# A change to a kernel

A Trainium2 kernel in raw Bass. Each change is traced through the code before it is run; then its result is given, and at the end why.

## The inputs

From the reference program:

~~~python
D_MODEL = 1024
BATCH = 1
SEQ = 256
DEPTH = 2
DEC_BATCH = 1
DEC_SEQ = 32
PAST_LEN = 256
CHUNK = 64
MIX_W = 256
N_BRANCH = 4
NORM_EPS = 1e-6
A_HEADS = 4
A_HEAD = 64
A_DECAY_LORA = 32
A_AAA_LORA = 32
A_GATE_LORA = 64
A_GN_EPS = 64e-5
A_SIZES = (MIX_W, MIX_W, MIX_W, A_DECAY_LORA, A_AAA_LORA, A_GATE_LORA)
A_PROJ = sum(A_SIZES)
B_HEADS = 4
B_HEAD = 64
B_IDX_HEADS = 4
B_IDX_DIM = 32
B_TOPK = 256
B_QBLOCK = 128
B_SIZES = (B_HEADS * B_HEAD, B_HEAD, B_HEAD, B_IDX_HEADS * B_IDX_DIM, B_IDX_DIM, B_IDX_HEADS)
B_PROJ = sum(B_SIZES)
C_GROUPS = 4
C_GROUP_W = MIX_W // C_GROUPS
C_WINDOWS = (2, 4, 8, 16)
C_STATE = max(C_WINDOWS) - 1
D_HEADS = 4
D_KV_HEADS = 2
D_GROUP = D_HEADS // D_KV_HEADS
D_HEAD = 64
WINDOW = 128
D_SIZES = (D_HEADS * D_HEAD, D_KV_HEADS * D_HEAD, D_KV_HEADS * D_HEAD)
D_PROJ = sum(D_SIZES)
GATE_PROJ = N_BRANCH * D_MODEL
TOP_SIZES = (A_PROJ, B_PROJ, MIX_W, D_PROJ, GATE_PROJ)
P_IN = sum(TOP_SIZES)
REL_BUCKETS = 32
REL_MAX_DIST = 128
~~~

The reference program's inputs, by name, type and shape:

~~~text
x_prompt: float32 [1, 256, 1024]
x_sample: float32 [1, 32, 1024]
state_a_shift: float32 [2, 1, 1, 896]
state_a_wkv: float32 [2, 1, 4, 64, 64]
cache_b_k: float32 [2, 1, 256, 64]
cache_b_v: float32 [2, 1, 256, 64]
cache_b_idx: float32 [2, 1, 256, 32]
state_c_pool: float32 [2, 1, 15, 256]
cache_d_k: float32 [2, 1, 128, 2, 64]
cache_d_v: float32 [2, 1, 128, 2, 64]
norm_mix: float32 [2, 1024]
w_in: float32 [2, 1024, 6308]
a_mu: float32 [2, 896]
a_w0: float32 [2, 256]
a_w2: float32 [2, 32, 256]
a_a0: float32 [2, 256]
a_a2: float32 [2, 32, 256]
a_g2: float32 [2, 64, 256]
a_kk: float32 [2, 4, 64]
a_ka: float32 [2, 4, 64]
a_rk: float32 [2, 4, 64]
a_ln_w: float32 [2, 4, 64]
a_ln_b: float32 [2, 4, 64]
b_qn: float32 [2, 64]
b_kn: float32 [2, 64]
c_w: float32 [2, 4, 64, 64]
c_scale: float32 [2, 256]
d_qn: float32 [2, 64]
d_kn: float32 [2, 64]
d_sink: float32 [2, 4]
rel_bias: float32 [32, 8]
w_branch: float32 [2, 4, 256, 1024]
w_out: float32 [2, 1024, 1024]
norm_ffn: float32 [2, 1024]
f_gate: float32 [1, 1024, 2816]
f_up: float32 [1, 1024, 2816]
f_down: float32 [1, 2816, 1024]
router: float32 [1, 1024, 8]
e_gate: float32 [1, 8, 1024, 3584]
e_up: float32 [1, 8, 1024, 3584]
e_down: float32 [1, 8, 3584, 1024]
~~~

## The kernel

This version passes the check below. Parts that the changes do not touch are left out, as marked.

~~~python
from contextlib import ExitStack
import numpy as np
import concourse.bass as bass
from concourse import mybir
F32 = mybir.dt.float32
I32 = mybir.dt.int32
U32 = mybir.dt.uint32
ALU = mybir.AluOpType
ACT = mybir.ActivationFunctionType
AXX = mybir.AxisListType.X
P = 128
D = 1024
KD = D // P
TP, TS = 256, 32
T = TP + TS
# ... lines 16 to 18 left out
CST = 15
CHUNK = 64
BLK = [(0, 128), (128, 128), (256, 32)]
# ... lines 22 to 28 left out
SEL_P, SEL_S = 64, 72
EPS = 1e-6
GN_EPS = 64e-5
INV_SQRT_E = float(np.exp(-0.5))
BANNED = -3.0e38
TAKEN = -3.4e38
TAKEN_LINE = -3.2e38
ZC = CST + TP + CST + TS
CP0, CS0 = CST, CST + TP + CST
JW = 512
RELW = 640
# ... lines 40 to 50 left out
for _name, _n in (("ident", 128), ("mean_d", 128), ("sum64", 128), ("twice", 128), ("four", 128),
                  ("upper", 256), ("lower", 128), ("half", 2), ("adm", 384), ("win", 384),
# ... lines 53 to 56 left out
SHEETS = [("in", t) for t in range(18)] + [("gate", 0, d) for d in range(KD)]
for _i in (2, 3, 1):
    for _half in range(2):
        SHEETS += [("branch", _i, _half)] + [("gate", _i, d) for d in range(4 * _half, 4 * _half + 4)]
# ... lines 61 to 66 stand in the diff
    def __call__(self, name, k=1):
        self.n[name] = self.n.get(name, 0) + k
        return self.n[name]
def build(nc, a, o):
    with ExitStack() as ctx:
# ... lines 72 to 82 left out
        ps = ctx.enter_context(nc.psum_tensor("ps", [P, 8, 512], F32))
        rel_row_dram = nc.dram_tensor("rel_row", [8, RELW], F32, kind="Internal")
# ... lines 85 to 135 left out
        T_rel = v3(table, 8, JW)
        vbc3 = v3(vbc, 2, 64)
        t288 = rt_[:, :]
        sig2 = v3(lw_, 2, T)
# ... lines 140 to 144 left out
        def c_(name, n=None, rows=P, off=0):
            a0 = CC[name] + off
            return const[0:rows, a0:a0 + n]
# ... lines 148 to 159 left out
        at_ = cut((("lg", 1152), ("bm", 1152), ("PT", 1024), ("work", 288), ("kdup", T), ("kirep", T), ("vB", 192),
                   ("vD", 384), ("wi", 12), ("m8", 8), ("rstd", 6 * T)))
        po = cut((("pa", 2 * ZC), ("pb", 2 * ZC)))
        ff = cut((("sg", 2 * T), ("hT", 2 * T), ("h_tm", 3 * D), ("G", 3 * CAP), ("Gw", 3 * CAP), ("Sel", T)))
# ... lines 164 to 177 left out
        lg = at_("lg").rearrange("p (h k) -> p h k", h=4)
        bm = at_("bm").rearrange("p (h k) -> p h k", h=4)
        PT = at_("PT").rearrange("p (b h q) -> p b h q", b=2, h=4)
        PTs = at_("PT")[:, 0:384].rearrange("p (b h q) -> p b h q", b=3, h=4)
        work = at_("work")
        kdup, kirep = at_("kdup"), at_("kirep")
        vB = at_("vB").rearrange("p (b v) -> p b v", b=3)
        vD = at_("vD").rearrange("p (b v) -> p b v", b=3)
# ... lines 186 to 191 stand in the diff
        hT = ff("hT").rearrange("p (b t) -> p b t", b=2)
        h_tm = ff("h_tm").rearrange("p (b d) -> p b d", b=3)
        hg = ga_[:, 0:KD * CAP].rearrange("p (k c) -> p k c", k=KD)
        yE = ga_[:, KD * CAP:KD * CAP + D]
# ... lines 196 to 210 left out
        def _(sp):
# ... lines 212 to 252 left out
        def _(pool):
# ... lines 254 to 257 left out
            pool.dma_start(work[0:32, 0:8], a["rel_bias"]).then_inc(s["rel_in"], 16)
            pool.dma_start(arena[0:32, 1152:1152 + RELW], a["bucket"]).then_inc(s["rel_in"], 16)
            for l in range(L):
# ... lines 261 to 287 left out
                pool.wait_ge(s["S_up"], 5 * (l + 1))
# ... lines 289 to 295 left out
        def _(pe):
# ... lines 297 to 299 left out
            def sheet(l, key):
                return slot[:, (44 * l + SHEET_AT[key] // 3) % RING, SHEET_AT[key] % 3, :]
            def take(l, key):
                if SHEET_AT[key] % 3 == 0:
                    pe.wait_ge(*ring_full_at(44 * l + SHEET_AT[key] // 3))
            def free_upto(first, l, k):
                to_mix = MIX - RING if l == L - 1 else MIX
                done = min(k // 3, to_mix) if freed[0] < to_mix else k // 3
                if done > freed[0]:
                    first.then_inc(s["mix_free" if freed[0] < to_mix else "chunk_free"], done - freed[0])
                    freed[0] = done
# ... lines 311 to 315 left out
            def col_tile(l, key, bank, signal, keep=0, h_waits=False):
                take(l, key)
                w = sheet(l, key).rearrange("p (k c) -> p k c", k=KD)
                src = m if key[0] == "out" else h
                for k in range(KD):
                    if h_waits:
                        pe.wait_ge(s["h_made"], n("h_made"))
                    i = mm(ps[:, bank, 0:T], w[:, k, :], src[:, k], start=(k == 0), stop=(k == KD - 1))
                    if k == 0:
                        free_upto(i, l, SHEET_AT[key] - keep)
                i.then_inc(s[signal], 1)
            def in_tiles(l, t0, t1):
                for t in range(t0, t1):
                    if t >= 2:
                        pe.wait_ge(s["in_made"], 18 * l + t - 1)
                    col_tile(l, ("in", t), t % 2, "in_full", h_waits=(t == 0))
# ... lines 332 to 337 left out
                    col_tile(l, ("gate", 0, d), d % 2, "ga_full")
# ... lines 339 to 365 left out
            def attn_prep():
                pe.wait_ge(s["qk_made"], n("qk_made"))
                pe.wait_ge(s["y_2_made"], n("y_2_made"))
                mm(ps[:, 2, 0:T], c_("twice", 128, 64), zq[0:64, 2], start=True, stop=True)
                mm(ps[:, 3, 0:T], c_("four", 128, 32), zk[0:32], start=True, stop=True)
                for b, (t0, nt) in enumerate(BLK):
                    for q, src in enumerate((zq[:, 2], zv, zk)):
                        i = nc.tensor.transpose(ps[0:nt, 4 + q, 128 * b:128 * b + 128], src[:, t0:t0 + nt], ident)
                i.then_inc(s["prep_full"], 1)
                pe.wait_ge(s["prep_made"], n("prep_made", 2))
            def flip_table():
                pe.wait_ge(s["table_in"], 16 * 8)
                for hh in range(8):
                    if hh >= 4:
                        pe.wait_ge(s["flip_made"], hh - 3)
                    mm(ps[:, 2 + hh % 4, :], c_("flip", 128), T_rel[:, hh, :], start=True, stop=True) \
                        .then_inc(s["flip_full"], 1)
                pe.wait_ge(s["flip_made"], 8)
            def index_scores(b):
                t0, nt = BLK[b]
                nk = (128, 256, 288)[b]
                for hh in range(4):
                    r = slice(32 * hh, 32 * hh + 32)
                    q = zi[r, t0:t0 + nt]
                    if b < 2:
                        i = mm(ps[0:nt, 2 + hh, 0:nk], q, kirep[r, 0:nk], start=True, stop=True)
                    else:
# ... lines 393 to 399 stand in the diff
                for hh in range(4):
                    j, par = hh // 2, hh % 2
                    r = slice(64 * par, 64 * par + 64)
                    q = zq[r, j + (0 if kind == "B" else 3), t0:t0 + nt]
                    k = kdup[r] if kind == "B" else zq[r, 5]
                    kc = kbc[r, :] if kind == "B" else dkc[r, :]
                    if b < 2:
                        i = mm(ps[0:nt, 2 + hh, 0:nk], q, k[:, 0:nk], start=True, stop=True)
                    else:
                        w = 256 if kind == "B" else 128
# ... lines 410 to 428 stand in the diff
                    for kb, (k0, nk) in enumerate(kbs):
                        new = b < 2 or kb == len(kbs) - 1
                        if kind == "B":
                            v = vB[0:nk, kb if b < 2 else 2] if new else vbc3[:, kb]
                        else:
                            v = (vD[0:nk, kb if b < 2 else 2] if new else dvc[:, :])[:, 64 * par:64 * par + 64]
# ... lines 435 to 467 stand in the diff
                nch = nt // cs
                levels = 5 if cs == 64 else 4
                for bank, lhs in ((2, bt), (4, kt)):
                    for hh in range(4):
                        j, r = hh // 2, slice(64 * (hh % 2), 64 * (hh % 2) + 64)
                        i = mm(ps[0:nt, bank + hh % 2, 2 * nt * j:2 * nt * j + 2 * nt].rearrange("p (c t) -> p c t", c=2),
                               lhs[r, j, tk], AR[r, j, :, tk], start=True, stop=True)
                    i.then_inc(s["wBK_full"], 1)
                for hh in range(4):
# ... lines 477 to 482 stand in the diff
                        for j in range(2):
# ... lines 484 to 489 stand in the diff
                    i = mm(ps[0:nt, 7, 64 * hh:64 * hh + 64], KM[0:nt, hh, 0, 0:nt], TV[0:nt, 64 * hh:64 * hh + 64],
                           start=True, stop=True)
                i.then_inc(s["akv_full"], 1)
                def square(lv):
                    if lv < levels:
# ... lines 495 to 499 left out
                               start=True, stop=True)
# ... lines 501 to 506 stand in the diff
                    for hh in range(4):
                        i = mm(ps[0:nt, 6, nt * hh:nt * hh + nt], LM[0:nt, hh, 0:nt], Pm[0:nt, hh, 0:nt],
                               start=True, stop=True)
                    i.then_inc(s["PX_full"], 1)
# ... lines 511 to 522 stand in the diff
                    for par in range(2):
                        mm(ps[64 * par:64 * par + 64, 3, oc], GH[0:nt, 0, 2 * j + par, :], BM[0:nt, 2 * j + par, 1, 0:nt],
# ... lines 525 to 530 stand in the diff
                        i = mm(ps[:, 4, 256 * c + 128 * j:256 * c + 128 * j + 128],
# ... lines 532 to 542 stand in the diff
                        mm(ps[:, 5, jc], TBK[0:nt, 0, jc], GM[0:nt, c, 1, 2 * j:2 * j + 2, :].rearrange("p h k -> p (h k)"),
                           start=True, stop=False)
# ... lines 545 to 550 stand in the diff
                        hh = 2 * j + par
# ... lines 552 to 554 left out
                    for c in range(nch):
                        si = 2 * b + c if b < 2 else 5
# ... lines 557 to 564 stand in the diff
                w1 = slot[:, nring % RING, 1, :].rearrange("p (k c) -> p k c", k=KD)
                for w, out in ((w0, banks[0]), (w1, banks[1])):
                    for k in range(KD):
                        if h_waits and w is w0:
# ... lines 569 to 685 left out
            def rel_rows():
                pe.wait_ge(s["rel_in"], 32)
                mm(ps[0:8, 2, 0:512], work[0:32, 0:8], arena[0:32, 1152:1664], start=True, stop=True)
                mm(ps[0:8, 3, 0:128], work[0:32, 0:8], arena[0:32, 1664:1792], start=True, stop=True) \
# ... lines 690 to 692 left out
            for l in range(L):
# ... lines 694 to 714 left out
                gates_a(l, 4, 8)
# ... lines 716 to 736 stand in the diff
                norm_mean(6)
# ... lines 738 to 742 left out
        def _(act):
# ... lines 744 to 751 left out
            def in_tiles(l):
                dest = [za[:, t] for t in range(7)] + [zq[:, 0], zq[:, 1], zq[:, 2], zi, zk, None, None, zq[:, 3],
                                                      zq[:, 4], zq[:, 5], zv]
                for t in range(18):
                    act.wait_ge(s["in_full"], n("in_full"))
                    if dest[t] is not None:
# ... lines 758 to 770 left out
                fn(rstd, zq, ACT.Square).then_inc(s["qk_sq"], 1)
            def lora_in():
                act.wait_ge(s["zs_made"], n("zs_made"))
                fn(t1[0:32, 0], zs[0:32, 6], ACT.Tanh)
                fn(t1[64:128, 0], zs[64:128, 6], ACT.Sigmoid).then_inc(s["lora_made"], 1)
            def lora_out():
                act.wait_ge(s["lora_full"], n("lora_full"))
                act.wait_ge(s["layer_in"], n("layer_in", 16 * 12))
                for j in range(2):
                    fn(log_w[:, j], ps[:, 2 + j, 0:T], ACT.Sigmoid, bias=pv_("a_w0", j))
                    fn(rate[:, j], ps[:, 4 + j, 0:T], ACT.Sigmoid, bias=pv_("a_a0", j))
# ... lines 782 to 784 left out
            def gates_a(d0, d1):
                for d in range(d0, d1):
                    act.wait_ge(s["ga_full"], n("ga_full"))
                    fn(gate_a[:, d], ps[:, d % 2, 0:T], ACT.Sigmoid).then_inc(s["ga_made"], 1)
# ... lines 789 to 791 left out
            def decays():
                act.wait_ge(s["logs_made"], n("logs_made"))
                fn(W, logsum, ACT.Exp)
                fn(Winv, logsum, ACT.Exp, scale=-1.0)
                fn(log_w, log_w, ACT.Exp).then_inc(s["w_made"], 1)
            def qk_root():
                act.wait_ge(s["qk_read"], n("qk_read"))
                fn(rstd, rstd, ACT.Sqrt).then_inc(s["qk_rt"], 1)
# ... lines 800 to 805 left out
            def index_relu(b):
# ... lines 807 to 813 stand in the diff
                nk = (128, 256, 288 if kind == "B" else 160)[b]
                act.wait_ge(s["lg_made"], n("lg_made"))
                if kind == "D":
                    fn(es[0:nt], es[0:nt], ACT.Exp)
                for hh in range(4):
                    i = fn(lg[0:nt, hh, 0:nk], lg[0:nt, hh, 0:nk], ACT.Exp, bias=nm[0:nt, hh:hh + 1],
                           accum_out=sm[0:nt, hh:hh + 1])
                i.then_inc(s["exp_made"], 1)
            def turn_out(kind, b):
                t0, nt = BLK[b]
                act.wait_ge(s["pt_full"], n("pt_full"))
                if b < 2:
                    for kb in range(b + 1):
                        i = fn(PT[:, kb], ps[:, 6 + kb, :].rearrange("p (h q) -> p h q", h=4), ACT.Copy)
                else:
                    full = 2 if kind == "B" else 1
# ... lines 830 to 846 stand in the diff
                act.wait_ge(s["wT_full"], n("wT_full"))
                fn(AV[0:nt, :, 0, :], ps[0:nt, 2, 0:256].rearrange("p (h k) -> p h k", h=4), ACT.Copy)
                fn(TV[0:nt], ps[0:nt, 2, 256:512], ACT.Copy)
                for c in range(nch):
                    if nch == 2:
                        fn(Vm[0:nt, c], ps[0:nt, 2, 256:512], ACT.Copy, scale=c_("half", 1, nt, c))
                    else:
                        fn(Vm[0:nt, c], ps[0:nt, 2, 256:512], ACT.Copy)
                fn(TBK[0:nt], ps[0:nt, 3, :].rearrange("p (c k) -> p c k", c=2), ACT.Copy).then_inc(s["T_up"], 1)
                act.wait_ge(s["akv_full"], n("akv_full"))
                fn(AV[0:nt, :, 1, :], ps[0:nt, 7, 0:256].rearrange("p (h k) -> p h k", h=4), ACT.Copy) \
                    .then_inc(s["akv_up"], 1)
                for lv in range(1, levels):
# ... lines 860 to 870 stand in the diff
            def head_norm():
# ... lines 872 to 880 left out
            def experts():
                for b, (t0, nt) in enumerate(BLK):
# ... lines 883 to 898 left out
                def expert(it, first, last):
# ... lines 900 to 913 left out
                    if not last:
# ... lines 915 to 924 left out
            for l in range(L):
# ... lines 926 to 936 left out
                if l == 0:
# ... lines 938 to 953 stand in the diff
        @block.vector
        def _(dve):
# ... lines 956 to 958 left out
            def then(ins):
                steps[0] += 1
                ins.then_inc(s["dve_step"], 1)
                dve.wait_ge(s["dve_step"], steps[0])
            def norm(gain, bank):
                dve.wait_ge(s["ms_full"], n("ms_full"))
                v.tensor_scalar(t288, ps[:, bank, 0:T], EPS, None, ALU.add).then_inc(s["ms_eps"], 1)
# ... lines 966 to 970 left out
            def time_shift(l):
# ... lines 972 to 974 left out
                for k, t in enumerate((TP - 1, T - 1)):
# ... lines 976 to 979 left out
                then(v.tensor_tensor(zs[:, :, TP:TP + 1], shift[:, :].unsqueeze(2), za[:, :, TP:TP + 1], ALU.subtract))
# ... lines 981 to 1014 left out
            def qk_norm():
                dve.wait_ge(s["qk_full"], n("qk_full"))
                v.tensor_scalar(rstd, ps[:, 2:8, 0:T], 1.0 / HD, EPS, ALU.mult, ALU.add).then_inc(s["qk_read"], 1)
                dve.wait_ge(s["qk_rt"], n("qk_rt"))
                then(v.reciprocal(rstd, rstd))
                for t, gain in enumerate(("b_qn", "b_qn", "b_kn", "d_qn", "d_qn", "d_kn")):
                    r1 = 64 if t == 2 else P
# ... lines 1022 to 1024 left out
            def pooling(l):
# ... lines 1026 to 1030 left out
                then(v.tensor_tensor(pa[:, :, 1:ZC], zc[:, :, 1:ZC], zc[:, :, 0:ZC - 1], ALU.add))
                then(v.tensor_tensor(pb[:, :, 3:ZC], pa[:, :, 3:ZC], pa[:, :, 1:ZC - 2], ALU.add))
                then(v.tensor_tensor(pa[:, 1, 7:ZC], pb[:, 1, 7:ZC], pb[:, 1, 3:ZC - 4], ALU.add))
                then(v.tensor_tensor(pb[hi, 1, 15:ZC], pa[hi, 1, 15:ZC], pa[hi, 1, 7:ZC - 8], ALU.add))
                for r, buf in ((lo, pa), (hi, pb)):
                    first = buf[r, :, CST:CST + 16]
                    i = v.tensor_tensor(first, first, const[r, CC["cnt"]:CC["cnt"] + 32].rearrange("p (j t) -> p j t", j=2),
# ... lines 1038 to 1050 left out
            def prep():
                dve.wait_ge(s["prep_full"], n("prep_full"))
                zk3 = ps[:, 6, 0:384].rearrange("p (b k) -> p b k", b=3)
                v.tensor_copy(vD[:, 0:2], ps[:, 5, 0:256].rearrange("p (b k) -> p b k", b=2))
                v.tensor_copy(vD[0:TS, 2], ps[0:TS, 5, 256:384])
# ... lines 1056 to 1091 stand in the diff
                then(v.tensor_reduce(mx[0:nt], z, AXX, ALU.max))
                if kind == "D":
                    then(v.tensor_tensor(mx[0:nt], mx[0:nt], sink[0:nt, :], ALU.max))
                    then(v.tensor_scalar(nm[0:nt], mx[0:nt], -1.0, None, ALU.mult))
                    v.tensor_tensor(es[0:nt], sink[0:nt, :], nm[0:nt], ALU.add).then_inc(s["lg_made"], 1)
                else:
                    v.tensor_scalar(nm[0:nt], mx[0:nt], -1.0, None, ALU.mult).then_inc(s["lg_made"], 1)
            def probs(kind, b):
                t0, nt = BLK[b]
                nk = (128, 256, 288 if kind == "B" else 160)[b]
                dve.wait_ge(s["exp_made"], n("exp_made"))
                if kind == "D":
                    then(v.tensor_tensor(sm[0:nt], sm[0:nt], es[0:nt], ALU.add))
# ... lines 1105 to 1110 stand in the diff
                    dve.wait_ge(s["br_full"], n("br_full"))
                    if br == 0:
                        g, bank = gate_a[:, d], d % 2
                    else:
                        dve.wait_ge(s["sig_made"], n("sig_made"))
                        g, bank = sig2[:, k % 2], 1
                    if br == 2:
                        v.tensor_tensor(m[:, d], g, ps[:, bank, 0:T], ALU.mult).then_inc(s["merged"], 1)
# ... lines 1119 to 1125 stand in the diff
                levels = 5 if nch == 2 else 4
                upper = const[0:nt, CC["upper"]:CC["upper"] + 256].rearrange("p (c t) -> p c t", c=2)[:, :, 0:nt]
                upper4 = upper.unsqueeze(1).to_broadcast([nt, 2, 2, nt])
                for bank, dst, signal in ((2, BM, "BM_made"), (4, KM, "dve_step")):
                    dve.wait_ge(s["wBK_full"], n("wBK_full"))
                    for par in range(2):
                        i = v.tensor_tensor(dst[0:nt, par::2, :, 0:nt],
                                            ps[0:nt, bank + par, 0:4 * nt].rearrange("p (j c t) -> p j c t", j=2, c=2),
# ... lines 1134 to 1140 left out
                for par in range(2):
                    v.tensor_tensor(LM[0:nt, par::2, 0:nt], ps[0:nt, 6 + par, 0:2 * nt].rearrange("p (j t) -> p j t", j=2),
                                    c_("lower", nt, nt).unsqueeze(1).to_broadcast([nt, 2, nt]), ALU.mult)
                v.tensor_tensor(Pm[0:nt, :, 0:nt], BM[0:nt, :, 0, 0:nt],
                                ident[0:nt, 0:nt].unsqueeze(1).to_broadcast([nt, 4, nt]), ALU.add).then_inc(s["P_up"], 1)
                n("P_up")
                for lv in range(1, levels + 1):
# ... lines 1148 to 1150 left out
                    dve.wait_ge(s["PX_full"], n("PX_full"))
                    v.tensor_tensor(Pm[0:nt, :, 0:nt], Pm[0:nt, :, 0:nt],
# ... lines 1153 to 1158 stand in the diff
                        i = v.tensor_scalar(GM[0:nt, c], GH[0:nt], c_("half", 1, nt, c), None, ALU.mult)
# ... lines 1160 to 1165 stand in the diff
                                ident.unsqueeze(1).to_broadcast([P, 2 * nch, P]), ALU.add).then_inc(s["AT_up"], 1)
                for c in range(nch):
                    so = 2 * b + c + 1 if b < 2 else 6
                    te = t0 + cs * (c + 1) - 1
                    dve.wait_ge(s["S_full"], n("S_full"))
                    for j in range(2):
# ... lines 1172 to 1177 stand in the diff
                dve.wait_ge(s["var_full"], n("var_full"))
                v.tensor_scalar(kk, ps[:, 4:6, 0:T], 1.0 / HD, GN_EPS, ALU.mult, ALU.add).then_inc(s["var_eps"], 1)
# ... lines 1180 to 1182 left out
                for j in range(2):
                    i = v.tensor_scalar(oT[:, j], oT[:, j], pv_("a_ln_w", j), pv_("a_ln_b", j), ALU.mult, ALU.add)
                then(i)
                then(v.tensor_tensor(oT, oT, bonus, ALU.add))
                v.tensor_tensor(oT, oT, gate_g, ALU.mult).then_inc(s["y_0_made"], 1)
            def add_out():
                for d in range(KD):
                    dve.wait_ge(s["out_full"], n("out_full"))
                    v.tensor_tensor(x[:, d], x[:, d], ps[:, d % 2, 0:T], ALU.add).then_inc(s["out_added"], 1)
            def dense():
# ... lines 1193 to 1195 left out
                def add(c, first):
                    for d in range(KD):
                        dve.wait_ge(s["down_full"], KD * c + d + 1)
                        if not first:
                            dve.wait_ge(s["ffn_added"], KD * c + d - KD + 1)
                        v.tensor_tensor(x[:, d], x[:, d], ps[:, 4 + d % 4, 0:T], ALU.add).then_inc(s["ffn_added"], 1)
                mult(0, 0)
                mult(1, 1)
                add(0, True)
# ... lines 1205 to 1260 left out
            def experts():
# ... lines 1262 to 1278 left out
                def add_result(before):
                    for d in range(KD):
                        dve.wait_ge(s["sc_full"], KD * before + d + 1)
                        v.tensor_tensor(x[:, d], x[:, d], ps[:, 2 + d % 2, 0:T], ALU.add).then_inc(s["moe_added"], 1)
# ... lines 1283 to 1303 left out
                with dve.Fori(0, passes) as p:
# ... lines 1305 to 1315 left out
                    for b, (t0, nt) in enumerate(BLK):
                        i = v.tensor_scalar(rpos[0:nt, b], rpos[0:nt, b], -float(CAP), None, ALU.add)
# ... lines 1318 to 1321 left out
            for l in range(L):
# ... lines 1323 to 1333 left out
                qk_norm()
                pool_out()
# ... lines 1336 to 1351 stand in the diff
                norm("norm_ffn", 6)
                if l == 0:
# ... lines 1354 to 1358 left out
def constants():
# ... lines 1360 to 1366 left out
    put("mean_d", np.full((P, P), 1.0 / D))
# ... lines 1368 to 1376 left out
    for b in range(2):
        qc, kc = (128 * b + i) // CHUNK, k // CHUNK
        nk = 128 * (b + 1)
# ... lines 1380 to 1383 left out
    win = np.array([[2, 8], [4, 16]])
# ... lines 1385 to 1394 left out
    rel = np.arange(RELW) - 383
# ... lines 1396 to 1401 left out
def kernel(**inputs):
# ... lines 1403 to 1419 left out
    for l in range(L):
        w = f["w_in"][l]
        tiles = {}
        for t in range(11):
            tiles[t] = w[:, P * t:P * t + P]
        tiles[11] = np.zeros((D, P), np.float32)
# ... lines 1426 to 1429 left out
        tiles[14], tiles[15] = wq[:, 0:128], wq[:, 128:256]
        tiles[16], tiles[17] = w[:, 1956:2084], w[:, 2084:2212]
        for n, key in enumerate(SHEETS):
# ... lines 1433 to 1464 left out
    for g in range(4):
        r0, c0 = 64 * (g % 2), 128 * (g // 2) + 64 * (g % 2)
# ... lines 1467 to 1474 left out
    for hh in range(4):
# ... lines 1476 to 1514 left out
~~~

## The check

Each version is built for the chip and then run in the instruction-level simulator with its race detector on. The run must end, and the outputs must be finite and agree with the reference within bounds. A version can fail by a data race, a semaphore race, a deadlock, NaN or inf, wrong values, a read of memory that it has not written, or a refusal by the build. The simulator fills memory that was never written with NaN and refuses most reads of bytes that still belong to an earlier tile.

## Change 1, to the kernel above

~~~diff
--- before.py
+++ after.py
@@ -61,6 +61,8 @@
 SHEETS += [("branch", 0, 0), ("branch", 0, 1)] + [("out", d) for d in range(KD)]
 SHEET_AT = {k: n for n, k in enumerate(SHEETS)}
 assert len(SHEETS) == 3 * MIX
+STEPS = [("D", 0, 2, (0, 1, 2), None), ("D", 1, 2, (3, 4, 5), None), ("D", 2, 2, (6, 7), 0),
+         ("B", 0, 3, (0, 1, 2), 1), ("B", 1, 3, (3, 4, 5), 2), ("B", 2, 3, (6, 7), None)]
 class Seen:
     def __init__(self):
         self.n = {}
@@ -186,6 +188,7 @@
         wi = at_("wi").rearrange("p (b v) -> p b v", b=3)
         m8 = at_("m8")
         rstd = at_("rstd").rearrange("p (n t) -> p n t", n=6)
+        relu = at_("rstd")[:, 0:1152].rearrange("p (h k) -> p h k", h=4)
         pa = po("pa").rearrange("p (j t) -> p j t", j=2)
         pb = po("pb").rearrange("p (j t) -> p j t", j=2)
         sg = ff("sg").rearrange("p (b t) -> p b t", b=2)
@@ -393,7 +396,6 @@
                         mm(ps[0:nt, 2 + hh, 0:256], q, kic[r, :], start=True, stop=True)
                         i = mm(ps[0:nt, 2 + hh, 256:288], q, kirep[r, t0:t0 + nt], start=True, stop=True)
                 i.then_inc(s["idx_full"], 1)
-                pe.wait_ge(s["idx_read"], n("idx_read"))
             def logits(kind, b):
                 t0, nt = BLK[b]
                 nk = (128, 256)[b] if b < 2 else 0
@@ -410,19 +412,23 @@
                         mm(ps[0:nt, 2 + hh, 0:w], q, kc, start=True, stop=True)
                         i = mm(ps[0:nt, 2 + hh, w:w + 32], q, k[:, t0:t0 + nt], start=True, stop=True)
                 i.then_inc(s["lg_full"], 1)
-            def weighted(kind, b):
+            def key_blocks(kind, b):
+                if b == 2:
+                    return [(0, 128), (128, 128), (256, 32)] if kind == "B" else [(0, 128), (128, 32)]
+                return [(0, 128), (128, 128)][:b + 1]
+            def turn_probs(kind, b):
                 t0, nt = BLK[b]
-                kbs = [(0, 128)] if b == 0 else [(0, 128), (128, 128)]
-                if b == 2:
-                    kbs = [(0, 128), (128, 128), (256, 32)] if kind == "B" else [(0, 128), (128, 32)]
-                pt = PT if b < 2 else PTs
                 pe.wait_ge(s["prob_made"], n("prob_made"))
-                for kb, (k0, nk) in enumerate(kbs):
+                for kb, (k0, nk) in enumerate(key_blocks(kind, b)):
                     for hh in range(4):
                         bank = 6 + kb if b < 2 else 6
                         c0 = 128 * hh if b < 2 else 128 * kb + 32 * hh
                         i = nc.tensor.transpose(ps[0:nk, bank, c0:c0 + nt], lg[0:nt, hh, k0:k0 + nk], ident[0:nt, 0:nt])
                 i.then_inc(s["pt_full"], 1)
+            def weighted(kind, b):
+                t0, nt = BLK[b]
+                kbs = key_blocks(kind, b)
+                pt = PT if b < 2 else PTs
                 pe.wait_ge(s["pt_made"], n("pt_made"))
                 for hh in range(4):
                     j, par = hh // 2, hh % 2
@@ -435,33 +441,71 @@
                         i = mm(ps[64 * par:64 * par + 64, 2, nt * j:nt * j + nt], v, pt[0:nk, kb, hh, 0:nt],
                                start=(kb == 0), stop=(kb == len(kbs) - 1))
                 i.then_inc(s["pv_full"], 1)
-            def merge(l, br, d0, d1):
-                for d in range(d0, d1):
-                    k0 = 32 * l + KD * (2, 3, 1, 0).index(br) + d
-                    key = ("branch", br, d // 4)
+            def gate_part(l, br, d, k0, k1):
+                done = KD * (2, 3, 1).index(br) + d
+                key = ("gate", br, d)
+                if k0 == 0:
                     if d % 4 == 0:
-                        take(l, key)
-                    bank = 1
-                    if br != 0:
-                        if k0 > 32 * l:
-                            pe.wait_ge(s["sig_made"], k0 - 8 * l)
-                        col_tile(l, ("gate", br, d), 0, "g_full", keep=d % 4 + 1)
-                        if k0 > 32 * l:
-                            pe.wait_ge(s["merged"], k0)
+                        take(l, ("branch", br, d // 4))
+                    take(l, key)
+                    if done:
+                        pe.wait_ge(s["sig_made"], 24 * l + done)
+                w = sheet(l, key).rearrange("p (k c) -> p k c", k=KD)
+                for k in range(k0, k1):
+                    i = mm(ps[:, 0, 0:T], w[:, k, :], h[:, k], start=(k == 0), stop=(k == KD - 1))
+                    if k == 0:
+                        free_upto(i, l, SHEET_AT[key] - d % 4 - 1)
+                if k1 == KD:
+                    i.then_inc(s["g_full"], 1)
+            def branch_part(l, br, d):
+                done = KD * (2, 3, 1, 0).index(br) + d
+                if br == 0:
+                    if d % 4 == 0:
+                        take(l, ("branch", br, d // 4))
+                    pe.wait_ge(s["merged"], 32 * l + done - (d > 0))
+                elif done:
+                    pe.wait_ge(s["merged"], 32 * l + done)
+                w = sheet(l, ("branch", br, d // 4)).rearrange("p (d k c) -> p d k c", d=4, k=2)
+                bank = d % 2 if br == 0 else 1
+                for k in range(2):
+                    i = mm(ps[:, bank, 0:T], w[:, d % 4, k, :], y[br][:, k], start=(k == 0), stop=(k == 1))
+                i.then_inc(s["br_full"], 1)
+            def attention(l):
+                for i, (kind, b, br, tiles, ahead) in enumerate(STEPS):
+                    first, last = tiles[0], tiles[-1]
+                    gate_part(l, br, first, 0, 2)
+                    if i:
+                        pe.wait_ge(s["pv_read"], n("pv_read"))
+                    if ahead is not None:
+                        index_scores(ahead)
+                    gate_part(l, br, first, 2, 5)
+                    if ahead is not None:
+                        pe.wait_ge(s["idx_read"], n("idx_read"))
+                    logits(kind, b)
+                    gate_part(l, br, first, 5, 8)
+                    branch_part(l, br, first)
+                    if len(tiles) == 3:
+                        gate_part(l, br, tiles[1], 0, 8)
+                        branch_part(l, br, tiles[1])
+                        turn_probs(kind, b)
+                        gate_part(l, br, last, 0, 8)
                     else:
-                        bank = d % 2
-                        pe.wait_ge(s["merged"], k0 - (d > 0))
-                    w = sheet(l, key).rearrange("p (d k c) -> p d k c", d=4, k=2)
-                    for k in range(2):
-                        i = mm(ps[:, bank, 0:T], w[:, d % 4, k, :], y[br][:, k], start=(k == 0), stop=(k == 1))
-                    i.then_inc(s["br_full"], 1)
+                        gate_part(l, br, last, 0, 4)
+                        turn_probs(kind, b)
+                        gate_part(l, br, last, 4, 8)
+                    branch_part(l, br, last)
+                    weighted(kind, b)
+                pe.wait_ge(s["pv_read"], n("pv_read"))
             def out_tiles(l):
                 pe.wait_ge(s["merged"], 32 * (l + 1))
                 for d in range(KD):
                     if d >= 2:
                         pe.wait_ge(s["out_added"], KD * l + d - 1)
                     col_tile(l, ("out", d), d % 2, "out_full")
-            def rwkv_block(b):
+            def rwkv_block(l, b):
+                tiles = (3 * b, 3 * b + 1, 3 * b + 2)[:3 if b < 2 else 2]
+                def fill(q, k0, k1):
+                    gate_part(l, 1, tiles[q], k0, k1)
                 t0, nt = BLK[b]
                 tk = slice(t0, t0 + nt)
                 cs = min(CHUNK, nt)
@@ -477,6 +521,7 @@
                     j, r = hh // 2, slice(64 * (hh % 2), 64 * (hh % 2) + 64)
                     i = mm(ps[0:nt, 6 + hh % 2, nt * j:nt * j + nt], AR[r, j, 0, tk], bt[r, j, tk], start=True, stop=True)
                 i.then_inc(s["wL_full"], 1)
+                fill(0, 0, 2)
                 pe.wait_ge(s["BM_made"], n("BM_made"))
                 for bank, (s0, s1) in ((2, (AR[:, :, 0], zs[:, 4:6])), (3, (bt, kt))):
                     for q, src in enumerate((s0, s1)):
@@ -484,6 +529,7 @@
                             i = nc.tensor.transpose(ps[0:nt, bank, 256 * q + 128 * j:256 * q + 128 * j + 128],
                                                     src[:, j, tk], ident)
                 i.then_inc(s["wT_full"], 1)
+                fill(0, 2, 4)
                 pe.wait_ge(s["P_up"], n("P_up"))
                 pe.wait_ge(s["T_up"], n("T_up"))
                 for hh in range(4):
@@ -501,6 +547,9 @@
                     i.then_inc(s["XY_full"], 1)
                 square(1)
                 for lv in range(1, levels + 1):
+                    if lv == 3:
+                        branch_part(l, 1, tiles[0])
+                    fill(0 if lv < 3 else 1, *((4, 6), (6, 8), (0, 2), (2, 4), (4, 6))[lv - 1])
                     pe.wait_ge(s["Y_up"], n("Y_up"))
                     if lv > 1:
                         pe.wait_ge(s["P_up"], n("P_up"))
@@ -511,12 +560,18 @@
                     if lv < levels:
                         pe.wait_ge(s["X_up"], n("X_up"))
                         square(lv + 1)
+                fill(1, *((6, 8) if levels == 5 else (4, 6)))
                 pe.wait_ge(s["P_up"], n("P_up"))
                 pe.wait_ge(s["akv_up"], n("akv_up"))
                 for hh in range(4):
                     i = mm(ps[0:nt, 2, 128 * hh:128 * hh + 128], Pm[0:nt, hh, 0:nt],
                            AV[0:nt, hh].rearrange("p c k -> p (c k)"), start=True, stop=True)
                 i.then_inc(s["GH_full"], 1)
+                if b < 2:
+                    branch_part(l, 1, tiles[1])
+                    fill(2, 0, 2)
+                else:
+                    fill(1, 6, 8)
                 pe.wait_ge(s["GH_up"], n("GH_up"))
                 for j in range(2):
                     oc = slice(nt * j, nt * j + nt)
@@ -525,6 +580,10 @@
                            start=True, stop=False)
                     i = mm(ps[:, 3, oc], ident, AR[:, j, 1, tk], start=False, stop=True)
                 i.then_inc(s["QT_full"], 1)
+                if b < 2:
+                    fill(2, 2, 4)
+                else:
+                    branch_part(l, 1, tiles[1])
                 pe.wait_ge(s["GM_up"], n("GM_up"))
                 for c in range(nch):
                     for j in range(2):
@@ -532,11 +591,13 @@
                                GM[0:nt, c, 0, 2 * j:2 * j + 2, :].rearrange("p h k -> p (h k)"),
                                TBK[0:nt, 0, 128 * j:128 * j + 128], start=True, stop=True)
                 i.then_inc(s["AT_full"], 1)
+                if b < 2:
+                    fill(2, 4, 6)
                 pe.wait_ge(s["AT_up"], n("AT_up"))
                 pe.wait_ge(s["QT_up"], n("QT_up"))
                 for c in range(nch):
                     si = 2 * b + c if b < 2 else 5
-                    if not (c == 0 and b != 1):
+                    if c:
                         pe.wait_ge(s["S_up"], n("S_up"))
                     for j in range(2):
                         jc = slice(128 * j, 128 * j + 128)
@@ -545,6 +606,10 @@
                         mm(ps[:, 5, jc], TBK[0:nt, 1, jc], Vm[0:nt, c, jc], start=False, stop=False)
                         i = mm(ps[:, 5, jc], AT[:, c, j, :], SS[:, si, j, :], start=False, stop=True)
                     i.then_inc(s["S_full"], 1)
+                    if b < 2 and c == 0:
+                        fill(2, 6, 8)
+                if b < 2:
+                    branch_part(l, 1, tiles[2])
                 for j in range(2):
                     oc = slice(nt * j, nt * j + nt)
                     for par in range(2):
@@ -557,8 +622,7 @@
                         i = mm(ps[:, 6, nt * j + cs * c:nt * j + cs * c + cs], SS[:, si, j, :], QT[:, j, cs * c:cs * c + cs],
                                start=False, stop=(c == nch - 1))
                 i.then_inc(s["O_full"], 1)
-                if b != 0:
-                    pe.wait_ge(s["S_up"], n("S_up"))
+                pe.wait_ge(s["S_up"], n("S_up"))
                 pe.wait_ge(s["O_up"], n("O_up"))
             def ffn_gu(nring, banks, src, signal, h_waits=False):
                 w0 = slot[:, nring % RING, 0, :].rearrange("p (k c) -> p k c", k=KD)
@@ -716,21 +780,14 @@
                 attn_prep()
                 if l == 0:
                     flip_table()
-                for kind, br in (("D", 2), ("B", 3)):
-                    for b in range(3):
-                        if kind == "B":
-                            index_scores(b)
-                        logits(kind, b)
-                        merge(l, br, (0, 3, 6)[b], (3, 6, 8)[b])
-                        weighted(kind, b)
-                        pe.wait_ge(s["pv_read"], n("pv_read"))
+                attention(l)
                 for b in range(3):
-                    merge(l, 1, (0, 3, 6)[b], (3, 6, 8)[b])
-                    rwkv_block(b)
+                    rwkv_block(l, b)
                 head_sums(oT, 2, None, "mu_full")
                 head_sums(t1, 4, "oc_sq", "var_full")
                 pe.wait_ge(s["y_0_made"], n("y_0_made"))
-                merge(l, 0, 0, 8)
+                for d in range(KD):
+                    branch_part(l, 0, d)
                 out_tiles(l)
                 mm(ps[:, 7, 0:1], ident, const[:, 0:1], start=True, stop=True) \
                     .then_inc(s["chunk_free" if l == L - 1 else "mix_free"], MIX - freed[0])
@@ -807,7 +864,7 @@
                 t0, nt = BLK[b]
                 nk = (128, 256, 288)[b]
                 act.wait_ge(s["idx_full"], n("idx_full"))
-                fn(lg[0:nt, :, 0:nk], ps[0:nt, 2:6, 0:nk], ACT.Relu, scale=float(32 ** -0.5 * 0.5)) \
+                fn(relu[0:nt, :, 0:nk], ps[0:nt, 2:6, 0:nk], ACT.Relu, scale=float(32 ** -0.5 * 0.5)) \
                     .then_inc(s["idx_read"], 1)
             def exps(kind, b):
                 t0, nt = BLK[b]
@@ -830,17 +887,29 @@
                     fn(at_("PT")[:, 0:128 * full], ps[:, 6, 0:128 * full], ACT.Copy)
                     i = fn(at_("PT")[0:TS, 128 * full:128 * full + 128], ps[0:TS, 6, 128 * full:128 * full + 128], ACT.Copy)
                 i.then_inc(s["pt_made"], 1)
+            def weighted_out(kind, b):
+                t0, nt = BLK[b]
                 act.wait_ge(s["pv_full"], n("pv_full"))
                 fn(y[1 if kind == "B" else 3][:, :, t0:t0 + nt], ps[:, 2, 0:2 * nt].rearrange("p (j t) -> p j t", j=2),
                    ACT.Copy).then_inc(s["pv_read"], 1)
-            def sigmoids(l, br, d0, d1):
-                for d in range(d0, d1):
-                    k0 = 24 * l + KD * (2, 3, 1).index(br) + d
-                    act.wait_ge(s["g_full"], n("g_full"))
-                    if k0 - 24 * l >= 2:
-                        act.wait_ge(s["merged"], 32 * l + k0 - 24 * l - 1)
-                    fn(sig2[:, k0 % 2], ps[:, 0, 0:T], ACT.Sigmoid).then_inc(s["sig_made"], 1)
-            def rwkv_block(b):
+            def sigmoid(l, br, d):
+                done = KD * (2, 3, 1).index(br) + d
+                act.wait_ge(s["g_full"], n("g_full"))
+                if done >= 2:
+                    act.wait_ge(s["merged"], 32 * l + done - 1)
+                fn(sig2[:, done % 2], ps[:, 0, 0:T], ACT.Sigmoid).then_inc(s["sig_made"], 1)
+            def attention(l):
+                for kind, b, br, tiles, ahead in STEPS:
+                    if ahead is not None:
+                        index_relu(ahead)
+                    sigmoid(l, br, tiles[0])
+                    exps(kind, b)
+                    if len(tiles) == 3:
+                        sigmoid(l, br, tiles[1])
+                    turn_out(kind, b)
+                    sigmoid(l, br, tiles[-1])
+                    weighted_out(kind, b)
+            def rwkv_block(l, b):
                 t0, nt = BLK[b]
                 nch = 2 if nt == 128 else 1
                 levels = 5 if nch == 2 else 4
@@ -860,11 +929,19 @@
                     act.wait_ge(s["XY_full"], n("XY_full"))
                     fn(BM[0:nt, :, 0, 0:nt], ps[0:nt, 4, 0:4 * nt].rearrange("p (h t) -> p h t", h=4), ACT.Copy) \
                         .then_inc(s["X_up"], 1)
+                    if lv == 2:
+                        sigmoid(l, 1, 3 * b)
                 n("XY_full")
+                if b < 2:
+                    sigmoid(l, 1, 3 * b + 1)
                 act.wait_ge(s["GH_full"], n("GH_full"))
                 fn(GH[0:nt], ps[0:nt, 2, :].rearrange("p (h g k) -> p g h k", h=4, g=2), ACT.Copy).then_inc(s["GH_up"], 1)
+                if b == 2:
+                    sigmoid(l, 1, 3 * b + 1)
                 act.wait_ge(s["QT_full"], n("QT_full"))
                 fn(QT[:, :, 0:nt], ps[:, 3, 0:2 * nt].rearrange("p (j t) -> p j t", j=2), ACT.Copy).then_inc(s["QT_up"], 1)
+                if b < 2:
+                    sigmoid(l, 1, 3 * b + 2)
                 act.wait_ge(s["O_full"], n("O_full"))
                 fn(oT[:, :, t0:t0 + nt], ps[:, 6, 0:2 * nt].rearrange("p (j t) -> p j t", j=2), ACT.Copy) \
                     .then_inc(s["O_up"], 1)
@@ -938,16 +1015,9 @@
                     for hh in range(8):
                         act.wait_ge(s["flip_full"], hh + 1)
                         fn(T_rel[:, hh, :], ps[:, 2 + hh % 4, :], ACT.Copy).then_inc(s["flip_made"], 1)
-                for kind, br in (("D", 2), ("B", 3)):
-                    for b in range(3):
-                        if kind == "B":
-                            index_relu(b)
-                        exps(kind, b)
-                        sigmoids(l, br, (0, 3, 6)[b], (3, 6, 8)[b])
-                        turn_out(kind, b)
+                attention(l)
                 for b in range(3):
-                    sigmoids(l, 1, (0, 3, 6)[b], (3, 6, 8)[b])
-                    rwkv_block(b)
+                    rwkv_block(l, b)
                 head_norm()
                 norm("out_added", KD * l + 1, 1)
                 dense() if l == 0 else experts()
@@ -1056,36 +1126,46 @@
                 v.tensor_copy(wi[:, 0:2], zk3[:, 0:2, 32:36])
                 v.tensor_copy(wi[0:TS, 2], zk3[0:TS, 2, 32:36]).then_inc(s["prep_made"], 1)
                 dve.wait_ge(s["prep_made"], n("prep_made", 2))
-            def choose(b):
+            def index_sums(b):
                 t0, nt = BLK[b]
                 nk = (128, 256, 288)[b]
                 w = work[0:nt, 0:nk]
                 dve.wait_ge(s["idx_read"], n("idx_read"))
                 w0 = wi[0:nt, b, 0:1]
                 if b < 2:
-                    then(v.scalar_tensor_tensor(w, lg[0:nt, 0, 0:nk], w0, c_("adm", nk, nt, 128 * b), ALU.mult, ALU.add))
+                    then(v.scalar_tensor_tensor(w, relu[0:nt, 0, 0:nk], w0, c_("adm", nk, nt, 128 * b), ALU.mult, ALU.add))
                 else:
-                    then(v.tensor_scalar(w, lg[0:nt, 0, 0:nk], w0, None, ALU.mult))
+                    then(v.tensor_scalar(w, relu[0:nt, 0, 0:nk], w0, None, ALU.mult))
                 for hh in range(1, 4):
-                    then(v.scalar_tensor_tensor(w, lg[0:nt, hh, 0:nk], wi[0:nt, b, hh:hh + 1], w, ALU.mult, ALU.add))
-                for _ in range((SEL_S if b == 2 else SEL_P) // 8):
+                    then(v.scalar_tensor_tensor(w, relu[0:nt, hh, 0:nk], wi[0:nt, b, hh:hh + 1], w, ALU.mult, ALU.add))
+            def choose(b, r0, r1):
+                t0, nt = BLK[b]
+                rounds = (SEL_S if b == 2 else SEL_P) // 8
+                w = work[0:nt, 0:(128, 256, 288)[b]]
+                for r in range(r0, min(r1, rounds)):
                     then(v.max(m8[0:nt], w))
                     then(v.match_replace(w, m8[0:nt], w, TAKEN))
-                then(v.tensor_scalar(w, w, TAKEN_LINE, -1e30, ALU.is_gt, ALU.mult))
+                if r1 >= rounds:
+                    then(v.tensor_scalar(w, w, TAKEN_LINE, -1e30, ALU.is_gt, ALU.mult))
+            def relation(kind, b):
+                t0, nt = BLK[b]
+                nk = (128, 256, 288 if kind == "B" else 160)[b]
+                j0 = (256, 128, 0 if kind == "B" else 128)[b]
+                return T_rel[0:nt, (0 if kind == "B" else 4):(4 if kind == "B" else 8), j0:j0 + nk]
+            def mask(kind, b):
+                t0, nt = BLK[b]
+                nk = (128, 256, 288)[b]
+                if kind == "B":
+                    mk = work[0:nt, 0:nk].unsqueeze(1).to_broadcast([nt, 4, nk])
+                elif b < 2:
+                    mk = c_("win", nk, nt, 128 * b).unsqueeze(1).to_broadcast([nt, 4, nk])
+                else:
+                    return
+                then(v.tensor_tensor(bm[0:nt, :, 0:nk], relation(kind, b), mk, ALU.add))
             def scores(kind, b):
                 t0, nt = BLK[b]
                 nk = (128, 256, 288 if kind == "B" else 160)[b]
-                j0 = (256, 128, 0 if kind == "B" else 128)[b]
-                rel = T_rel[0:nt, (0 if kind == "B" else 4):(4 if kind == "B" else 8), j0:j0 + nk]
-                if kind == "B":
-                    mask = work[0:nt, 0:nk].unsqueeze(1).to_broadcast([nt, 4, nk])
-                elif b < 2:
-                    mask = c_("win", nk, nt, 128 * b).unsqueeze(1).to_broadcast([nt, 4, nk])
-                else:
-                    mask = None
-                if mask is not None:
-                    then(v.tensor_tensor(bm[0:nt, :, 0:nk], rel, mask, ALU.add))
-                    rel = bm[0:nt, :, 0:nk]
+                rel = relation(kind, b) if (kind, b) == ("D", 2) else bm[0:nt, :, 0:nk]
                 dve.wait_ge(s["lg_full"], n("lg_full"))
                 z = lg[0:nt, :, 0:nk]
                 then(v.scalar_tensor_tensor(z, ps[0:nt, 2:6, 0:nk], 0.125, rel, ALU.mult, ALU.add))
@@ -1105,6 +1185,23 @@
                 then(v.reciprocal(rs[0:nt], sm[0:nt]))
                 z = lg[0:nt, :, 0:nk]
                 v.tensor_tensor(z, z, rs[0:nt].unsqueeze(2).to_broadcast([nt, 4, nk]), ALU.mult).then_inc(s["prob_made"], 1)
+            def attention(l):
+                mask("D", 0)
+                for i, (kind, b, br, tiles, ahead) in enumerate(STEPS):
+                    scores(kind, b)
+                    merge(l, br, tiles[0], tiles[0] + 1)
+                    if ahead is not None:
+                        index_sums(ahead)
+                    probs(kind, b)
+                    if ahead is not None:
+                        choose(ahead, 0, 4)
+                    if len(tiles) == 3:
+                        merge(l, br, tiles[1], tiles[1] + 1)
+                    if ahead is not None:
+                        choose(ahead, 4, 9)
+                    if i < 5:
+                        mask(*STEPS[i + 1][0:2])
+                    merge(l, br, tiles[-1], tiles[-1] + 1)
             def merge(l, br, d0, d1):
                 for d in range(d0, d1):
                     k = KD * (2, 3, 1, 0).index(br) + d
@@ -1119,7 +1216,7 @@
                     else:
                         then(v.tensor_tensor(g, g, ps[:, bank, 0:T], ALU.mult))
                         v.tensor_tensor(m[:, d], m[:, d], g, ALU.add).then_inc(s["merged"], 1)
-            def rwkv_block(b):
+            def rwkv_block(l, b):
                 t0, nt = BLK[b]
                 cs = min(CHUNK, nt)
                 nch = nt // cs
@@ -1153,6 +1250,8 @@
                                     ps[0:nt, 6, 0:4 * nt].rearrange("p (h t) -> p h t", h=4), ALU.add) \
                         .then_inc(s["P_up"], 1)
                     n("P_up")
+                    if lv == 3:
+                        merge(l, 1, 3 * b, 3 * b + 1)
                 dve.wait_ge(s["GH_up"], n("GH_up"))
                 for c in range(nch):
                     if nch == 2:
@@ -1160,6 +1259,7 @@
                     else:
                         i = v.tensor_copy(GM[0:nt, c], GH[0:nt])
                 i.then_inc(s["GM_up"], 1)
+                merge(l, 1, 3 * b + 1, 3 * b + 2)
                 dve.wait_ge(s["AT_full"], n("AT_full"))
                 v.tensor_tensor(AT[:, 0:nch].rearrange("p c j k -> p (c j) k"),
                                 ps[:, 4, 0:256 * nch].rearrange("p (c k) -> p c k", c=2 * nch),
@@ -1172,6 +1272,8 @@
                         i = v.scalar_tensor_tensor(SS[:, so, j, :], ps[:, 5, 128 * j:128 * j + 128], W[:, j, te:te + 1],
                                                    c_("sum64", 128), ALU.mult, ALU.mult)
                     i.then_inc(s["S_up"], 1)
+                if b < 2:
+                    merge(l, 1, 3 * b + 2, 3 * b + 3)
             def head_norm():
                 dve.wait_ge(s["mu_full"], n("mu_full"))
                 v.scalar_tensor_tensor(oT, ps[:, 2:4, 0:T], -1.0 / HD, oT, ALU.mult, ALU.add).then_inc(s["oc_made"], 1)
@@ -1336,16 +1438,9 @@
                 prep()
                 if l == 0:
                     dve.wait_ge(s["flip_made"], 8)
-                for kind, br in (("D", 2), ("B", 3)):
-                    for b in range(3):
-                        if kind == "B":
-                            choose(b)
-                        scores(kind, b)
-                        merge(l, br, (0, 3, 6)[b], (3, 6, 8)[b])
-                        probs(kind, b)
+                attention(l)
                 for b in range(3):
-                    merge(l, 1, (0, 3, 6)[b], (3, 6, 8)[b])
-                    rwkv_block(b)
+                    rwkv_block(l, b)
                 head_norm()
                 merge(l, 0, 0, 8)
                 add_out()
~~~

### Trace

1. Inventory, in the diff's order.
- `STEPS`: six steps of kind, block, branch, gate tiles and an index block computed ahead.
- `relu`: view of the first 1152 columns of `at_("rstd")`.
- `index_scores`: loses its `idx_read` wait.
- `key_blocks`/`turn_probs`/`weighted`: a split (`prob_made`, `pt_full`, `pt_made`, `pv_full`; banks 6, 7, 2).
- `gate_part`/`branch_part`: replace TensorE `merge` (banks 0 and 1, `sig_made`, `g_full`, `merged`, `br_full`, ring frees).
- TensorE `attention`: new order. `rwkv_block`: gate slices inside, `S_up` waits moved.
- ScalarE: `index_relu` writes `relu`; `weighted_out`, `sigmoid`, `attention`; sigmoids inside `rwkv_block`.
- VectorE: `index_sums`, `choose(b, r0, r1)`, `relation`, `mask`, `attention`; merges inside `rwkv_block`.
- Main loops call the new functions.

2. Does `relu` fit, and who still needs `rstd`? 6*288 = 1728 columns and 4*288 = 1152 are taken, so it fits. The `at_` offset is 4788, so `relu` is 4788..5940, clear of `lg`, `bm`, `PT`, `work`. `rstd` serves `qk_norm`, and TensorE passes `wait_ge(s["qk_made"]...)` in `attn_prep` before any `idx_full`. Whether a left-out RWKV cut shares those columns during attention is not printed.

3. Is `relu` overwritten while VectorE reads it? Block 1's relu needs `idx_full` from step 3, issued after `pv_read` of step 2. That follows `pt_made`, `pt_full`, `prob_made`. VectorE runs `index_sums(0)` with `then` before `probs` of step 2, so the reads are complete. Block 2 repeats this one step later. `relu` itself is written before `idx_read`, and `index_sums` waits for that.

4. Banks 2 to 5 in attention. Could `index_scores(0)` at step 2 hit a reader? `pv_read` covers ScalarE's read of bank 2, and `prob_made`, waited in the previous `turn_probs`, covers the score reads. Then `pe.wait_ge(s["idx_read"], n("idx_read"))` stands before `logits`. The removed wait is thus back for every `ahead`. There are three `idx_read` increments per layer, and three waits each on TensorE and VectorE. At i = 0 no `pv_read` is waited; one is waited at each of i = 1..5 and one after the loop, six in all.

5. Selection. `choose(b,0,4)` does rounds 0..3, and 4 >= rounds is false. `choose(b,4,9)` does 4..7 for 64/8 = 8 rounds and 4..8 for 72/8 = 9, then the final line runs once. `work` for B0 is finished in step 2, and `mask("B",0)` consumes it there before `index_sums(1)` writes it in step 3. `bm` is last read inside `scores` under `then`, then rewritten by `mask` at step end. D2 makes no mask and `scores` picks `relation`, width 160 from column 128, as the old code did. `mask("D",0)` runs after `flip_made` 8, at the old place. All of these chains have `then` between write and read.

6. Step 0 across engines, layer 0. TensorE: gate 0 k 0..7 with logits inside (`g_full` 1, `lg_full` 1), branch 0, gate 1 waits `sig_made` 1, branch 1 waits `merged` 1, `turn_probs` waits `prob_made` 1, gate 2 waits `sig_made` 2, branch 2 waits `merged` 2, `weighted`. ScalarE: sigmoid 0, exps, sigmoid 1, `turn_out`, sigmoid 2 (`merged` >= 1), `weighted_out`. VectorE: scores, merge 0, probs, merge 1, mask, merge 2. Each wait is fed by something earlier, so no cycle appears.

7. Step 2 (two tiles plus index) might be tighter. ScalarE begins with `index_relu(0)`, fed before gate k 2..4; sigmoid 6 follows, then exps. TensorE `gate_part(last,0,4)` waits `sig_made` 7, reached before exps. `turn_probs` needs probs, which needs merge 6 and `index_sums`, both fed. Gate 4..8 raises `g_full`, ScalarE takes it after `turn_out`, and `branch_part(last)` waits `merged` 7. Step 5 is alike without the index work.

8. Does splitting the gate sum damage accumulation? Start at k = 0 clears only bank 0 (the Trainium skill's PSUM page: the zero region is the output's bank in the quadrants written). Between slices the printed matmuls go to banks 2..7, and `branch_part` uses bank 1 only between whole gates. The sum survives. ScalarE's read of bank 0 closes at `pe.wait_ge(s["sig_made"], 24 * l + done)`, and bank 1 closes at `merged` 32l+done. Slot `done % 2` of `sig2` was last read by merge done-2, and `merged >= 32l+done-1` includes it.

9. First gate of a layer, done = 0: no wait, as bank 0's last user is gate_a tile 6. The visible barrier in between is `prep_made`; the ScalarE increment behind it is in left-out lines. The old `col_tile` also had no wait of its own there, and `logits` before it waited for nothing, so the change drops no order.

10. Ring frees. `SHEET_AT[key] - d % 4 - 1` is the current half's branch sheet, as before. At d = 4 of branch 1 (b = 1, tile 1) the free rides on k = 0 in level 3, after `branch_part(tiles[0])` for d = 3. TensorE matmuls complete in program order, so every older sheet has been read. `take` of the branch sheet precedes `take` of the gate, matching `SHEETS`. Branch data: B steps read `y[3]` only after `pv_read` of D2; branch 1 reads `y[1]` after the final `pv_read`.

11. `rwkv_block`, b = 0, done 16..18. Gate 0 slices: 0-2, 2-4, level 1 4-6, level 2 6-8 (`g_full`). ScalarE after its level 2 `X_up` takes sigmoid 16; both feeds precede TensorE's level 3. Level 3: branch 16 needs `merged` 16, gate 17 needs `sig_made` 17. VectorE merges 16 after level 3 `P_up`, while TensorE's level 4 wait needs only that `P_up`. Levels 4, 5 and the extra fill reach k 8; ScalarE sigmoid 17 comes before its `GH_full` wait, and that fill is issued before GH.

12. Same block, second part. Branch 17 waits `merged` 17, gate 18 waits `sig_made` 18. VectorE merges 17 after `GM_up`, before `AT_full`; branch 17 is already issued. ScalarE sigmoid 18 stands after `QT_up`; its gate ends in `fill(2, 6, 8)` after the c = 0 `S_full`, past the `QT_up` wait. `O_up` needs sigmoid 18 first, available. Block 1 repeats this with 19..21.

13. b = 2: levels 4, nch 1, tiles 6, 7. Gate 7 slices: 0-2 at level 3, 2-4 at level 4, 4-6, then 6-8 after `GH_full`. ScalarE raises `GH_up`, then takes sigmoid 23 (`merged` 22). Branch 23 comes after `QT_full` and before `GM_up`'s wait; VectorE merges it after `GM_up`. Eight gates, sigmoids and merges match, with nothing left over.

14. `S_up`: b = 0 waits for 1 and 2, b = 1 for 3 and 4, b = 2 for 5. Five increments per layer, agreeing with the Pool wait `5 * (l + 1)`. Block 1's c = 0 reads `SS[2]` after the wait for 2 at the end of block 0. Bank reuse at the next block: 2 `GH_up`, 3 `QT_up`, 4 `AT_up`, 5 `S_up`, 6 `O_up`, 7 `akv_up`; all are waited.

15. Branch 0: d = 0 waits `merged` 24, d = 1 waits 24, d = 2 waits 25, covering banks 0 and 1. The trace finds no cycle, no unordered pair and no wrong operand. The riskiest new access is ScalarE's write of `relu` over `rstd`, closed towards the earlier reader by `pe.wait_ge(s["qk_made"], n("qk_made"))` and towards `index_sums` by `prob_made`. What remains is an unseen overlay. The forecast is a pass.

Verdict before the run: it passes the check (chance of passing: 87 in 100).

### Result

The version passed the check.

## Why change 1 passed

A near version failed with a data race:

~~~text
PsumBankConflict: PSUM bank conflict (core 0): PE WRITE(ps) and the earlier DVE READ(ps) both use PSUM bank 5, partitions 0-31, and nothing orders them: the earlier instruction is DVE instruction #231 and engine PE is only synchronized with DVE instructions through #229.
[cut]
~~~

From that version to this one:

~~~diff
--- before.py
+++ after.py
@@ -598,5 +598,5 @@
                 for c in range(nch):
                     si = 2 * b + c if b < 2 else 5
-                    if not (c == 0 and b != 1):
+                    if c:
                         pe.wait_ge(s["S_up"], n("S_up"))
                     for j in range(2):
@@ -623,6 +623,5 @@
                                start=False, stop=(c == nch - 1))
                 i.then_inc(s["O_full"], 1)
-                if b != 0:
-                    pe.wait_ge(s["S_up"], n("S_up"))
+                pe.wait_ge(s["S_up"], n("S_up"))
                 pe.wait_ge(s["O_up"], n("O_up"))
             def ffn_gu(nring, banks, src, signal, h_waits=False):
~~~

The tightest place is bank 5 between RWKV blocks. VectorE's state update reads `ps[:, 5, 128 * j:128 * j + 128]`. The next block's `kt` product writes `bank + hh % 2`, which is 5 for odd `hh`, early in that block.

In the near version block 0 ended without an `S_up` wait (`if b != 0:`). Its second increment was awaited only before block 1's first state matmul, after the `kt` product. The message fits: VectorE #231 is likely the last read of chunk 1, and #229 the chunk 0 read whose `S_up` was awaited. The message names neither source line.

The passing version waits `S_up` at the end of every block and keeps only `if c:` inside, so the awaited counts stay 1 to 5 per layer.

The kernel before the change had the same conditional waits. There TensorE's `merge` ran between blocks, and its later tiles waited on `merged` increments that VectorE made only after the state reads. Moving those tiles inside the block removed that cover: block 1's first `merged` wait now comes at level 3.

The deciding rule, from the message and the Trainium skill's PSUM page, is that two engines' accesses to one bank and quadrant must be ordered. The near version on a chip: not run.

The trace in hindsight. The forecast was right. Step 14 decided it: it counts `S_up` as 1 and 2, 3 and 4, then 5, and closes bank 5 by `S_up`. It did not say that the old `merge` between blocks had supplied this order.

Step 11 is false in "TensorE's level 4 wait needs only that `P_up`". Level 4 also waits on `Y_up`, whose increment is in left-out lines, and on `X_up` before squaring. No cycle follows from that, since branch 16 and all of gate 16, the TensorE work that merge 16 needs, are issued before those waits; the later gate 17 slices come after them, but merge 16 does not need them.

Steps 2 and 9 rested on left-out lines, the arena overlay and the ScalarE increment of `prep_made`. The pass settles both for the simulator.

To carry over. When work that ran between two blocks is moved inside them, list the waits that went with it and check, for each PSUM bank the next block writes first, that the previous block's last reader is awaited before that write.
